# A change to a kernel

A Trainium2 kernel in Tile. Each change is traced through the code before it is run; then its result is given, and at the end why.

## The inputs

From the reference program:

~~~python
D_MODEL = 2048
BATCH = 1
SEQ = 256
DEPTH = 1
CHUNK = 64
SB_HEADS = 8
SB_HEAD_DIM = 128
SB_WIDTH = SB_HEADS * SB_HEAD_DIM
Q_BLOCK = 128
SGU_GROUPS = 8
SGU_GROUP_DIM = 128
SGU_WIDTH = SGU_GROUPS * SGU_GROUP_DIM
SGU_BLOCK = 128
N_BRANCHES = 2
IN_COLS = 3 * SB_WIDTH + 2 * SGU_WIDTH + N_BRANCHES * D_MODEL
N_GROUPS = 4
EXPERTS_PER_GROUP = 8
N_EXPERTS = N_GROUPS * EXPERTS_PER_GROUP
TOP_K_INNER = 2
D_EXPERT = 512
EXPERT_BLOCK = 128
LN_EPS = 1e-5
DEEPNORM_ALPHA = (2.0 * DEPTH) ** 0.25
DEEPNORM_BETA = (8.0 * DEPTH) ** -0.25
kernel_name = "chunk_causal_hybrid_sb_sgu_hmoe_deepnorm"
_drawn_inputs = setup_inputs
def setup_inputs(seed: int = 0) -> dict:
    key = jax.random.key(seed)
    ks = jax.random.split(key, 24)
    f32 = jnp.float32
    d = D_MODEL
    def nrm(k, shape, scale):
        return jax.random.normal(k, shape, f32) * scale
    return {
        "x": nrm(ks[0], (BATCH, SEQ, d), 1.0),
        "c": nrm(ks[1], (BATCH, d), 1.0),
        "w_ada": nrm(ks[2], (DEPTH, d, 6 * d), d ** -0.5),
        "b_ada": nrm(ks[3], (DEPTH, 6 * d), 0.01),
        "w_in": nrm(ks[4], (DEPTH, d, IN_COLS), d ** -0.5),
        "sgu_w": nrm(ks[5], (DEPTH, SGU_GROUPS, SGU_BLOCK, SGU_BLOCK), 0.5 * SGU_BLOCK ** -0.5),
        "sgu_b": 1.0 + nrm(ks[6], (DEPTH, SGU_GROUPS, SGU_BLOCK), 0.02),
        "sgu_ln_g": 1.0 + nrm(ks[7], (DEPTH, SGU_WIDTH), 0.02),
        "sgu_ln_b": nrm(ks[8], (DEPTH, SGU_WIDTH), 0.02),
        "w_proj_a": nrm(ks[9], (DEPTH, SB_WIDTH, d), SB_WIDTH ** -0.5),
        "w_proj_b": nrm(ks[10], (DEPTH, SGU_WIDTH, d), SGU_WIDTH ** -0.5),
        "w_out": nrm(ks[11], (DEPTH, d, d), DEEPNORM_BETA * d ** -0.5),
        "ln1_g": 1.0 + nrm(ks[12], (DEPTH, d), 0.02),
        "ln1_b": nrm(ks[13], (DEPTH, d), 0.02),
        "w_group": nrm(ks[14], (DEPTH, d, N_GROUPS), d ** -0.5),
        "b_group": nrm(ks[15], (DEPTH, N_GROUPS), 0.01),
        "w_router": nrm(ks[16], (DEPTH, d, N_EXPERTS), d ** -0.5),
        "b_router": nrm(ks[17], (DEPTH, N_EXPERTS), 0.01),
        "w_gate": nrm(ks[18], (DEPTH, N_EXPERTS, d, D_EXPERT), d ** -0.5),
        "w_up": nrm(ks[19], (DEPTH, N_EXPERTS, d, D_EXPERT), d ** -0.5),
        "w_down": nrm(ks[20], (DEPTH, N_EXPERTS, D_EXPERT, d), DEEPNORM_BETA * D_EXPERT ** -0.5),
        "ln2_g": 1.0 + nrm(ks[21], (DEPTH, d), 0.02),
        "ln2_b": nrm(ks[22], (DEPTH, d), 0.02),
    }
def setup_inputs(seed=0):
    import zlib
    import numpy as np
    out = dict(_drawn_inputs(seed))
    spreads = {}
    factors = {'b_ada': 4.654,
     'sgu_b': 8.0,
     'sgu_ln_g': 36.078,
     'sgu_ln_b': 36.112,
     'b_group': 64.0,
     'b_router': 19.984,
     'ln2_g': 7.489,
     'ln2_b': 7.803}
    for name, (base, spread) in spreads.items():
        noise = np.random.default_rng([zlib.crc32(name.encode()), seed]).standard_normal(out[name].shape)
        drawn = base * np.exp(spread * noise) if base else spread * noise
        out[name] = __import__('jax').numpy.asarray(drawn.astype(out[name].dtype))
    for name, factor in factors.items():
        out[name] = (out[name] * factor).astype(out[name].dtype)
    return out
~~~

## The kernel

This version passes the check below. Parts that the changes do not touch are left out, as marked.

~~~python
import math
from contextlib import ExitStack
import concourse.bass as bass
import concourse.tile as tile
from concourse import mybir
from concourse._compat import with_exitstack
F32 = mybir.dt.float32
F32R = mybir.dt.float32r
I32 = mybir.dt.int32
AF = mybir.ActivationFunctionType
ALU = mybir.AluOpType
AX = mybir.AxisListType
D = 2048
KT = 16
NT = 2
T = 256
H = 8
G = 8
NE = 32
EPS = 1e-5
ALPHA = 2.0 ** 0.25
FAR = 1000.0
NST = 4
NW = 6
NM8 = 8
NMORE = 2
ADA3 = (2, 1, 0, 0, 1, 1, 0, 1, 1, 1)
ADAM = (1, 1, 1, 1, 1, 1, 1, 1, 2, 1, 1, 1, 1, 1, 1, 1)
ADAO = (1, 1, 1, 1)
PACE0 = (2, 2, 0, 0, 0, 0, 0, 0, 0, 0)
PACE1 = (1, 1, 1, 0, 1, 1, 1, 2, 1, 0)
PACE2 = (0, 2, 2, 1, 1, 0, 1, 1, 1, 0)
# ... lines 33 to 38 stand in the diff
    nc = tc.nc
    E = mybir.EngineType
    ctx.enter_context(tc.manual_schedule(engines={E.SP, E.Pool}))
    cp = ctx.enter_context(tc.tile_pool(name="consts", bufs=1))
    wk = ctx.enter_context(tc.tile_pool(name="work", bufs=1))
    ps = ctx.enter_context(tc.tile_pool(name="psum", bufs=1, space=bass.MemoryType.PSUM))
    V, S, P, TE = nc.vector, nc.scalar, nc.gpsimd, nc.tensor
    def m8(name, dt=F32):
        return wk.tile([128, D], dt, name=name, tag="m8", bufs=NM8)
    def w8(name, dt=F32):
        return wk.tile([128, D], dt, name=name, tag="w", bufs=NW)
    def k4(name, dt=F32):
        return wk.tile([128, 1024], dt, name=name, tag="k4", bufs=1)
    def k2(name, dt=F32):
        return wk.tile([128, 512], dt, name=name, tag="k2", bufs=4)
    def k1(name, dt=F32):
        return wk.tile([128, 256], dt, name=name, tag="k1", bufs=5)
    def pa(name):
        return ps.tile([128, 512], F32, name=name, tag="pa", bufs=4)
    def pb(name):
        return ps.tile([128, 512], F32, name=name, tag="pb", bufs=4)
    def blocks(t, n=4):
        return [t[:, 512 * i:512 * (i + 1)] for i in range(n)]
    def row_bcast(v):
        return bass.AP(tensor=v.tensor, offset=v.offset, ap=[[0, 128], [1, D]])
    ring = [cp.tile([128, D], F32, name=f"ring{i}") for i in range(NST)]
    at = [0]
    def chunk(src, cond=None):
        t = ring[at[0] % len(ring)]
        at[0] += 1
        dst = t if len(src.shape) == 2 else t.rearrange("p (a b) -> p a b", a=src.shape[1])
        if cond is None:
            nc.sync.dma_start(dst, src)
        else:
            nc.sync.dma_start(dst, src, cond=cond)
        return t
    cact = cp.tile([128, KT], F32, name="cact")
    S.dma_start(cact, c_t)
    bcol = cp.tile([128, 6 * KT], F32, name="bcol")
    S.dma_start(bcol, b_adac)
    brc = cp.tile([36, 1], F32, name="brc")
    S.dma_start(brc, b_r)
    lnc = cp.tile([128, 2, G], F32, name="lnc")
    S.dma_start(lnc, sgu_ln)
    wr = cp.tile([128, KT, 36], F32, name="wr")
    S.dma_start(wr, w_r)
    l1c = cp.tile([128, 3, KT], F32, name="l1c")
    S.dma_start(l1c[:, 0:2], ln1_c)
    ones = cp.tile([128, 128], F32, name="ones")
    V.memset(ones, 1.0)
    V.memset(l1c[:, 2:3], 1.0)
    before = cp.tile([128, 128], F32, name="before")
    P.affine_select(before, ones, [[1, 128]], ALU.is_gt, 0.0, base=0, channel_multiplier=-1)
    notbefore = cp.tile([128, 128], F32, name="notbefore")
    V.tensor_scalar(notbefore, before, -1.0, 1.0, op0=ALU.mult, op1=ALU.add)
    ident = cp.tile([128, 128], F32, name="ident")
    P.affine_select(ident, ones, [[1, 128]], ALU.is_equal, 0.0, base=0, channel_multiplier=-1)
    quart = cp.tile([128, 1], F32, name="quart")
    V.memset(quart, 0.0)
    for r in range(4):
        V.memset(quart[32 * r:32 * r + 1], 1.0)
    eps = cp.tile([128, 1], F32, name="eps")
    V.memset(eps, EPS)
    desc = cp.tile([128, 8], F32, name="desc")
    P.iota(desc, pattern=[[-1, 8]], base=8, channel_multiplier=0, allow_small_or_imprecise_dtypes=True)
    slotc = cp.tile([128, 11], F32, name="slotc")
    V.memset(slotc, -1.0)
    for r in range(4):
        P.iota(slotc[32 * r:32 * r + 32, 0:1], pattern=[[0, 1]], base=0, channel_multiplier=1,
               allow_small_or_imprecise_dtypes=True)
    for h in range(2):
        P.iota(slotc[64 * h:64 * h + 64, 1 + h:9:2], pattern=[[64, 4]], base=32, channel_multiplier=1,
               allow_small_or_imprecise_dtypes=True)
        P.iota(slotc[64 * h:64 * h + 64, 9 + h:10 + h], pattern=[[0, 1]], base=0, channel_multiplier=1,
# ... lines 113 to 120 stand in the diff
    ecol = cp.tile([32, 2], F32, name="ecol")
    P.iota(ecol, pattern=[[0, 2]], base=0, channel_multiplier=1, allow_small_or_imprecise_dtypes=True)
    V.memset(erow[:, 0:1], 1e6)
    V.memset(ecol[0:1, 1:2], 1e6)
    csg = cp.tile([128, KT], F32, name="csg")
    S.activation(csg, cact, AF.Silu)
    V.tensor_scalar(bcol[:, KT:2 * KT], bcol[:, KT:2 * KT], 1.0, None, op0=ALU.add)
    V.tensor_scalar(bcol[:, 4 * KT:5 * KT], bcol[:, 4 * KT:5 * KT], 1.0, None, op0=ALU.add)
    def stats(parts, name):
        st = wk.tile([128, 4, 6], F32, name=f"st_{name}", tag="st", bufs=4)
        for i, p in enumerate(parts):
            V.bn_stats(st[:, i], p)
        return moments(st, len(parts), name)
    def moments(st, n, name):
        mv = wk.tile([128, 4], F32, name=f"mv_{name}", tag="mv", bufs=4)
        V.bn_aggr(mv[:, 0:2], st[:, :n])
        S.activation(mv[:, 3:4], mv[:, 1:2], AF.Sqrt, bias=eps)
# ... lines 138 to 140 left out
    def turn_x():
        X = []
        for n in range(NT):
            t = m8(f"x{n}")
            nc.sync.dma_start(t, x[n * 128:(n + 1) * 128])
            X.append(t)
        for n in range(NT):
            mv = stats(blocks(X[n]), f"x{n}")
            V.tensor_scalar(X[n], X[n], mv[:, 0:1], mv[:, 2:3], op0=ALU.subtract, op1=ALU.mult)
        for kp in range(8):
            pt = pb(f"pt{kp}")
            for k in range(2):
                for n in range(NT):
                    TE.transpose(pt[:, k * 256 + n * 128:k * 256 + (n + 1) * 128],
                                 X[n][:, (2 * kp + k) * 128:(2 * kp + k + 1) * 128], ident)
            S.copy(nT[kp // 4][:, (kp % 4) * 512:(kp % 4 + 1) * 512], pt)
    def split(w):
        wh, wl = w8("wh", F32R), w8("wl", F32R)
        S.copy(wh, w)
        V.tensor_sub(wl, w, wh)
        return wh, wl
    def split_out(dh, dl, src):
        S.copy(dh, src)
        V.tensor_sub(dl, src, dh)
    def mm3(acc, lh, ll, rh, rl, first, last):
        TE.matmul(acc, lh, rh, start=first, stop=False)
        TE.matmul(acc, lh, rl, start=False, stop=False)
        TE.matmul(acc, ll, rh, start=False, stop=last)
    big = wk.tile([128, KT * SLOTS], F32R, name="hT", tag="big", bufs=1)
    hh, hl = big[:, :2 * D], big[:, 2 * D:4 * D]
    def hT(part, kt, c0=0, c1=256):
        return part[:, kt * 256 + c0:kt * 256 + c1]
    w_at = [0]
    def in_chunk():
        i = w_at[0]
        w_at[0] += 1
        return split(chunk(w_in[i]))
    def row_part(accs, parts, kts, w, c0, first, last):
        wh, wl = parts
        for k, kt in enumerate(kts):
            s = slice(k * w + c0, k * w + c0 + 512)
# ... lines 182 to 184 left out
    def col_part(accs, parts, kts, w, c0):
        wh, wl = parts
        for t in range(4):
            for k, kt in enumerate(kts):
                s = slice(k * w + c0 + t * 128, k * w + c0 + (t + 1) * 128)
# ... lines 190 to 194 left out
        for kt in range(KT):
# ... lines 196 to 199 left out
    def ada_part(v, src, k0, wd):
        pg = pb(f"pg{v}")
        comp = k2(f"comp{v}")[:, :wd]
        for i, a in enumerate(src):
            w = chunk(a)
            for k in range(D // wd):
                kt = D // wd * i + k
                col, ws = csg[:, kt:kt + 1], w[:, wd * k:wd * (k + 1)]
# ... lines 208 to 240 left out
    def in_stage(kts):
        w = D // len(kts)
        first, last = kts[0] == 0, kts[-1] == KT - 1
        for kt in kts:
# ... lines 245 to 247 left out
        for dst in (None, sut, qT, kT_, vtv):
            for g in range(2):
                c0 = g * 512 % w
# ... lines 251 to 264 left out
    gate1, gate2 = [None], [None]
# ... lines 266 to 304 left out
    def grow(extra):
        nonlocal ring
        r = at[0] % len(ring)
        ring = ring[r:] + ring[:r] + extra
        at[0] = 0
    def shrink(gone):
        nonlocal ring
        r = at[0] % len(ring)
        ring = [t for t in ring[r:] + ring[:r] if not any(t is g for g in gone)]
        at[0] = 0
# ... lines 315 to 328 left out
    nc.sync.dma_start(bsg, bass.AP(tensor=sgu_b.tensor, offset=sgu_b.offset, ap=[[0, 128], [1, 1024]]))
# ... lines 330 to 393 left out
    def head_sum(b):
        for i in range(2):
            zs, sp = tall[b][i], tall[b][2 + i]
# ... lines 397 to 419 left out
    heads.enter_context(tc.manual_schedule(engines={E.PE, E.Activation, E.DVE}))
# ... lines 421 to 441 left out
    for sg in kept:
# ... lines 443 to 446 left out
    def mT(part, kt, c0=0, c1=256):
# ... lines 448 to 458 left out
        for b, (oh, ol, sg) in enumerate(((oah, oal, sa), (obh, obl, sb))):
# ... lines 460 to 468 left out
    big = wk.tile([128, KT * SLOTS], F32, name="tl", tag="big", bufs=1)
    t_ = [big[:, n * D:(n + 1) * D] for n in range(NT)]
# ... lines 471 to 482 left out
    st1 = [wk.tile([128, 4, 6], F32, name=f"st_t{n}", tag="st", bufs=4) for n in range(NT)]
    def residual(g, n, acc):
        s = slice(g * 512, (g + 1) * 512)
        y = k2("yt")
        V.tensor_mul(y, acc, g1[:, s])
        V.scalar_tensor_tensor(t_[n][:, s], t_[n][:, s], ALPHA, y, op0=ALU.mult, op1=ALU.add)
        V.bn_stats(st1[n][:, g], t_[n][:, s])
    plT = pb("plT")[:36, :256]
    def turn(kp):
        pt = pb(f"ptr{kp}")
        for k in range(2):
            for n in range(NT):
                TE.transpose(pt[:, k * 256 + n * 128:k * 256 + (n + 1) * 128],
                             t_[n][:, (2 * kp + k) * 128:(2 * kp + k + 1) * 128], ident)
        tT = k2("tT")
        S.copy(tT, pt)
        return tT
    def route(kp, tT):
        for k in range(2):
            kt = 2 * kp + k
            TE.matmul(plT, wr[:, kt], tT[:, k * 256:(k + 1) * 256], start=kt == 0, stop=kt == KT - 1)
    c4 = cp.tile([36, 4], F32, name="c4")
    rowc = cp.tile([128, 4, 36], F32, name="rowc")
    def fold_shift():
        pr0 = pb("pr0")
        for kt in range(KT):
            TE.matmul(pr0[:36, 0:1], wr[:, kt], cols["sh2"][:, kt:kt + 1], start=kt == 0, stop=kt == KT - 1)
        V.tensor_add(c4[:, 3:4], pr0[:36, 0:1], brc)
        V.tensor_mul(wr, wr, cols["sc2"][:, :, None].to_broadcast([128, KT, 36]))
    def fold_scale():
        pr1 = pb("pr1")
        for kt in range(KT):
            TE.matmul(pr1[:36, 0:3], wr[:, kt], l1c[:, :, kt], start=kt == 0, stop=kt == KT - 1)
        V.tensor_copy(c4[:, 0:3], pr1[:36, 0:3])
        V.tensor_mul(wr, wr, l1c[:, 1, :, None].to_broadcast([128, KT, 36]))
    def fold_rows():
        prc = pb("prc")
        for i in range(4):
            TE.transpose(prc[:, i * 64:i * 64 + 36], c4[:, i:i + 1].to_broadcast([36, 128]), ident[:36, :36])
        V.tensor_copy(rowc, prc[:, :256].rearrange("p (i e) -> p i e", i=4)[:, :, :36])
    for g in range(4):
        accs = [pa(f"y{g}{n}") for n in range(NT)]
        for q in range(4):
            wh, wl = split(chunk(w_o[g * 4 + q]))
            for n in range(NT):
                for k in range(4):
                    kt = 4 * q + k
                    s = slice(k * 512, (k + 1) * 512)
                    mm3(accs[n], mT(mh, kt, n * 128, n * 128 + 128), mT(ml, kt, n * 128, n * 128 + 128),
                        wh[:, s], wl[:, s], kt == 0, kt == KT - 1)
# ... lines 533 to 542 left out
                route(kp, turn(kp))
    ctx.enter_context(tc.manual_schedule(engines={E.PE, E.Activation, E.DVE}))
    xa = [w8(f"xa{n}") for n in range(NT)]
    nh = [m8(f"nh{n}", F32R) for n in range(NT)]
    nl = [m8(f"nl{n}", F32R) for n in range(NT)]
    nst = at[0] % NST
    ring = ring[nst:] + ring[:nst]
    ring += [w8(f"ringw{i}") for i in range(4)] + [m8(f"ringm{i}") for i in range(4)]
    at[0] = 0
    def sources(e):
        return [w_gu[e, c] for c in range(8)] + [w_down[e, j * 128:(j + 1) * 128] for j in range(4)]
    def load(src, cond=None, new=()):
        t = [chunk(a, None if c in new else cond) for c, a in enumerate(src)]
        return t[:8], t[8:]
    def some(i):
        return nc.sync.value_load(cnt[:1, CS + i:CS + i + 1], min_val=0, max_val=T) > 0
    def load_place(i):
        e = nc.sync.value_load(cnt[:1, ES + i:ES + i + 1], min_val=0, max_val=NE - 1)
        return load([a.rearrange("a p c -> (a p) c") for a in sources(bass.ds(e, 1))], some(i), (8, 9) if i == 1 else ())
    first_weights = load(sources(0))
    sc = [None, None]
    def norm_a(n, mv):
        V.scalar_tensor_tensor(xa[n], t_[n], mv[:, 0:1], l1g, op0=ALU.subtract, op1=ALU.mult)
        c = wk.tile([128, 8], F32, name=f"sc{n}", tag=f"sc{n}")
        V.scalar_tensor_tensor(xa[n], xa[n], mv[:, 2:3], l1b, op0=ALU.mult, op1=ALU.add, accum_out=c[:, 0:1])
        V.tensor_scalar(c[:, 1:2], c[:, 0:1], -1.0 / D, None, op0=ALU.mult)
        V.scalar_tensor_tensor(c[:, 6:7], mv[:, 0:1], -1.0, mv[:, 2:3], op0=ALU.mult, op1=ALU.mult)
        sc[n] = (mv, c)
    def norm_b(n):
        c = sc[n][1]
        S.activation(nh[n], xa[n], AF.Square, bias=c[:, 1:2], accum_out=c[:, 2:3])
        S.activation(c[:, 3:4], c[:, 2:3], AF.Sqrt, bias=eps, scale=1.0 / D)
    def norm_c(n):
        mv, c = sc[n]
        V.reciprocal(c[:, 4:5], c[:, 3:4])
        V.tensor_mul(c[:, 5:6], c[:, 1:2], c[:, 4:5])
    def normed(n, dst):
        c = sc[n][1]
        S.activation(dst, xa[n], AF.Identity, bias=c[:, 5:6], scale=c[:, 4:5])
    def part(n):
        mv, c = sc[n]
        V.scalar_tensor_tensor(tmp[:, n], rowc[:, 1], c[:, 6:7], rowc[:, 0], op0=ALU.mult, op1=ALU.add)
        V.scalar_tensor_tensor(tmp[:, n], rowc[:, 2], c[:, 1:2], tmp[:, n], op0=ALU.mult, op1=ALU.add)
        V.scalar_tensor_tensor(lg[:, n], pl[:, n * 64:n * 64 + 36], mv[:, 2:3], tmp[:, n], op0=ALU.mult, op1=ALU.add)
    def rt(shape, name):
        return wk.tile([128] + shape, F32, name=name, tag=name)
    lg = rt([NT, 36], "lg")
    pp = rt([2, NT, NE], "pp")
    rw = rt([2, NT, NE], "rw")
    tmp = pp.rearrange("p a n e -> p (a n e)")[:, :NT * 36].rearrange("p (n e) -> p n e", n=NT)
# ... lines 593 to 595 left out
    mvs.append(moments(st1[1], 4, "t1"))
# ... lines 597 to 601 left out
    lT = k1("lT")
    S.copy(lT[:36], plT)
    pl = pb("pl")
    for n in range(NT):
        TE.transpose(pl[:, n * 64:n * 64 + 36], lT[:36, n * 128:(n + 1) * 128], ident[:36, :36])
    ioslot = k2("ioslot")
    P.iota(ioslot, pattern=[[1, 512]], base=0, channel_multiplier=0, allow_small_or_imprecise_dtypes=True)
    norm_b(0)
    norm_a(1, mvs[1])
    norm_b(1)
    norm_c(0)
    part(0)
    part(1)
    c = sc[0][1]
    V.tensor_scalar(t_[0], xa[0], c[:, 1:2], c[:, 4:5], op0=ALU.add, op1=ALU.mult)
    norm_c(1)
    normed(0, nh[0])
# ... lines 619 to 626 stand in the diff
    def first_max(vals, w, name):
        m = rt([NT, 1], name + "m")
        V.tensor_reduce(m, vals, axis=AX.X, op=ALU.max)
        oh = rt([NT, w], name + "o")
        V.tensor_tensor(oh, vals, m.to_broadcast([128, NT, w]), op=ALU.is_equal)
        V.tensor_mul(oh, oh, desc[:, None, :w].to_broadcast([128, NT, w]))
        f = rt([NT, 1], name + "f")
        V.tensor_reduce(f, oh, axis=AX.X, op=ALU.max)
        V.tensor_tensor(oh, oh, f.to_broadcast([128, NT, w]), op=ALU.is_equal)
        return m, oh
    gl = lg[:, :, 0:4]
    gm, go = first_max(gl, 4, "g")
    gob = go[:, :, :, None].to_broadcast([128, NT, 4, 8])
    el = rw[:, 0].rearrange("p n (g e) -> p n g e", g=4)
    V.tensor_mul(el, lg[:, :, 4:36].rearrange("p n (g e) -> p n g e", g=4), gob)
    ig = rt([NT, 8], "ig")
    V.tensor_reduce(ig, el.rearrange("p n g e -> p n e g"), axis=AX.X, op=ALU.add)
    m1, o1 = first_max(ig, 8, "e1")
    ig2 = rt([NT, 8], "ig2")
    V.scalar_tensor_tensor(ig2, o1, -1e30, ig, op0=ALU.mult, op1=ALU.add)
    m2, o2 = first_max(ig2, 8, "e2")
    ee = rt([2, NT, NE], "ee")
    for k, o in ((0, o1), (1, o2)):
        V.tensor_tensor(ee[:, k].rearrange("p n (g e) -> p n g e", g=4), gob,
                        o[:, :, None, :].to_broadcast([128, NT, 4, 8]), op=ALU.mult)
    V.tensor_add(eh[:, 0:2], ee[:, 0], ee[:, 1])
    pcn = pb("pcn")[:NE, :128]
    for n in range(NT):
        TE.matmul(pcn, eh[:, n], ones, start=n == 0, stop=n == NT - 1)
    cntT = k1("cntT")[:NE, :128]
    V.tensor_copy(cntT, pcn)
    pk = pb("pk")
    TE.matmul(pk[:, :96], before, eh.rearrange("p a e -> p (a e)"), start=True, stop=False, skip_group_check=True)
    TE.matmul(pk[:, 32:64], ones, eh[:, 0], start=False, stop=False, skip_group_check=True)
    TE.matmul(pk[:, :96], cntT, before[:NE, None, :NE].to_broadcast([NE, 3, NE]), start=False, stop=True,
              skip_group_check=True)
    for n in range(NT):
        TE.matmul(pk[:, 96:128], ones, eh[:, n], start=n == 0, stop=n == NT - 1, skip_group_check=True)
    ge = rt([NT, 4], "ge")
    V.tensor_tensor(ge, gl, gm.to_broadcast([128, NT, 4]), op=ALU.subtract)
    S.activation(ge, ge, AF.Exp)
    w2 = rt([NT, 1], "w2")
    V.tensor_sub(w2, m2, m1)
    S.activation(w2, w2, AF.Exp)
    for n in range(NT):
        S.activation(xa[n], xa[n], AF.Copy, scale=ALPHA)
    pos = pk[:, :64].rearrange("p (n e) -> p n e", n=NT)
    for k in range(2):
        V.tensor_mul(pp[:, k], ee[:, k], pos)
    p2 = rt([2, NT], "p2")
    V.tensor_reduce(p2, pp, axis=AX.X, op=ALU.add)
    hot = k4("hot", F32R)
    for n in range(NT):
        ht = k2("ht")
# ... lines 681 to 696 stand in the diff
    V.scalar_tensor_tensor(kc[:, 0:1], cntT[:, 0:1], float(NE), ecol[:, 1:2], op0=ALU.mult, op1=ALU.subtract)
    V.tensor_tensor(srt[:, 0], pk[:NE, 64:96], ident[:NE, :NE], op=ALU.mult)
    V.tensor_scalar(kr, kr, kc[:, 0:1], None, op0=ALU.is_gt)
    V.tensor_reduce(kc[:, 2:3], srt[:, 0], axis=AX.X, op=ALU.add)
    V.tensor_reduce(kc[:, 1:2], kr, axis=AX.X, op=ALU.add)
    for j, v in ((1, kc[:, 2:3]), (0, cntT[:, 0:1]), (2, ecol[:, 0:1])):
        V.tensor_scalar(srt[:, j], place, kc[:, 1:2], v, op0=ALU.is_equal, op1=ALU.mult)
# ... lines 704 to 712 stand in the diff
        for n in range(NT):
            TE.matmul(pg, nh[n][:, s], hot[:, n * 512:(n + 1) * 512], start=n == 0, stop=False)
            TE.matmul(pg, nl[n][:, s], hot[:, n * 512:(n + 1) * 512], start=False, stop=n == NT - 1)
        if kt % 2:
            V.tensor_scalar(xs[:, kt, :512], pg, cols["sc2"][:, kt:kt + 1], cols["sh2"][:, kt:kt + 1], op0=ALU.mult,
                            op1=ALU.add)
        else:
            S.activation(xs[:, kt, :512], pg, AF.Identity, bias=cols["sh2"][:, kt:kt + 1],
                         scale=cols["sc2"][:, kt:kt + 1])
    rwe = k2("rwe")
    rwT = k2("rwT")
    def weights():
        pg_ = rt([NT, 1], "pgrp")
        V.tensor_reduce(pg_, ge, axis=AX.X, op=ALU.add)
        V.reciprocal(pg_, pg_)
        w1 = rt([NT, 1], "w1")
        V.tensor_scalar(w1, w2, 1.0, None, op0=ALU.add)
# ... lines 730 to 732 left out
        V.tensor_mul(pp[:, 0], ee[:, 0], w1.to_broadcast([128, NT, NE]))
        V.tensor_mul(pp[:, 1], ee[:, 1], w2.to_broadcast([128, NT, NE]))
        V.tensor_add(rw[:, 1], pp[:, 0], pp[:, 1])
        far = rt([NT, NE], "far")
        V.tensor_scalar(far, eh[:, 0:2], -FAR, FAR, op0=ALU.mult, op1=ALU.add)
        V.tensor_tensor(far, far, first[:, None, :].to_broadcast([128, NT, NE]), op=ALU.subtract)
        V.tensor_tensor(rw[:, 0], pos, far, op=ALU.add)
    def weights_turned():
        prt = pb("prt")
        for a in range(2):
            for n in range(NT):
                TE.transpose(prt[:32, a * 256 + n * 128:a * 256 + (n + 1) * 128], rw[:, a, n], ident)
        V.tensor_copy(rwe[:32], prt[:32, :])
        pro = pb("pro")
        TE.matmul(pro[:32], srt[:, 3], rwe[:32], start=True, stop=True)
        V.tensor_copy(rwT[:32], pro[:32, :])
    misc, y4 = m8("misc"), m8("y4")
    g64 = misc[:, :1024].rearrange("p (b c) -> p b c", b=2)
    xnb = [misc[:, 1024 + 512 * i:1536 + 512 * i].rearrange("p (k s) -> p k s", k=KT) for i in range(2)]
    ring[8:8] = [m8(f"ringl{i}") for i in range(2)]
    at[0] = 0
    def gate2_halves():
        for b in range(2):
            for h in range(2):
                j = 2 * b + h
                for r in range(2):
                    S.copy(g64[64 * h + 32 * r:64 * h + 32 * r + 32, b], gate2[0][32 * j:32 * j + 32, :])
    P.memset(y4, 0.0)
    xw = k4("xw").rearrange("p (k s) -> p k s", k=KT)
    def slot_rows(psl, col, sl=None):
        sl = k1("sl") if sl is None else sl
# ... lines 764 to 838 stand in the diff
        if rep == 128:
            lhs = lhs.to_broadcast([32, 128])
        else:
            t = k1("selt")[:32, :128]
            V.tensor_copy(t.rearrange("p (e s) -> p e s", s=rep), lhs[:, :, None].to_broadcast([32, c1 - c0, rep]))
            lhs = t
        TE.matmul(psl, lhs, rwT[:32], start=True, stop=True)
# ... lines 846 to 853 stand in the diff
        if c == 2:
# ... lines 855 to 910 stand in the diff
                s = xa[n][:, 512 * b:512 * (b + 1)]
# ... lines 912 to 957 stand in the diff
    V.scalar_tensor_tensor(mv[:, 1], m12[:, 0], 1.0 / D, nsh, op0=ALU.mult, op1=ALU.add)
    V.tensor_scalar(mv[:, 0], m12[:, 0], 1.0 / D, None, op0=ALU.mult)
    V.tensor_mul(mv[:, 1], mv[:, 1], mv[:, 1])
    V.scalar_tensor_tensor(mv[:, 2], m12[:, 1], 1.0 / D, mv[:, 1], op0=ALU.mult, op1=ALU.subtract)
    S.activation(mv[:, 3], mv[:, 2], AF.Sqrt, bias=eps)
    for n in range(NT):
        for b in range(4):
            t = xa[n][:, 512 * b:512 * (b + 1)]
            V.scalar_tensor_tensor(t, t, mv[:, 0, n:n + 1], l2g[b], op0=ALU.subtract, op1=ALU.mult)
            if n == 0 and b == 0:
                V.reciprocal(mv[:, 3], mv[:, 3])
            V.scalar_tensor_tensor(t, t, mv[:, 3, n:n + 1], l2b[b], op0=ALU.mult, op1=ALU.add)
            if b % 2:
                nc.sync.dma_start(out[n * 128:(n + 1) * 128, 512 * b - 512:512 * (b + 1)],
                                  xa[n][:, 512 * b - 512:512 * (b + 1)])
def _lay(i):
# ... lines 974 to 977 left out
    def turned(c0, n):
        return w[:, c0:c0 + n * 128].reshape(16, 128, n, 128).transpose(2, 1, 0, 3).reshape(n, 128, 2048)
    def rows(m, c0, n):
        return m[:, c0:c0 + n * 512].reshape(4, 4, 128, n, 512).transpose(3, 0, 2, 1, 4).reshape(n * 4, 128, 2048)
# ... lines 982 to 984 left out
    first = np.stack([rows(w, c, 1) for c in (4096, 4608, 3072, 3584, 0, 512, 1024, 1536, 2048, 2560)], 1)[1:]
# ... lines 986 to 989 left out
    gu = np.stack([a("w_gate")[0], a("w_up")[0]], 2)
    gu = gu.reshape(32, 8, 2, 128, 2, 512).transpose(0, 1, 3, 2, 4, 5).reshape(32, 8, 128, 2048)
# ... lines 992 to 996 left out
    arrays = dict(
        x=a("x")[0], c_t=a("c")[0].reshape(16, 128).T, w_ada1=wa1, w_ada2=wa2, b_ada=a("b_ada")[0],
        b_adac=a("b_ada")[0].reshape(96, 128).T, w_in=w_in,
        sgu_wt=a("sgu_w")[0].transpose(2, 0, 1), sgu_b=a("sgu_b")[0],
        sgu_ln=np.stack([a("sgu_ln_g")[0], a("sgu_ln_b")[0]]).reshape(2, 8, 128).transpose(2, 0, 1),
        w_pr=pr, w_o=rows(a("w_out")[0], 0, 4), w_r=w_r,
        b_r=np.concatenate([a("b_group")[0], a("b_router")[0]])[:, None], w_gu=gu, w_down=a("w_down")[0],
        ln1_c=np.stack([a("ln1_b")[0].reshape(16, 128), a("ln1_g")[0].reshape(16, 128)]).transpose(2, 0, 1),
        ln1_g=a("ln1_g")[0], ln1_b=a("ln1_b")[0], ln2_g=a("ln2_g")[0], ln2_b=a("ln2_b")[0])
    return {n: np.ascontiguousarray(v) for n, v in arrays.items()}
def kernel(**inputs):
# ... lines 1008 to 1011 left out
    args = [nc.dram_tensor(n, v.shape, mybir.dt.from_np(v.dtype), kind="ExternalInput").ap()
            for n, v in arrays.items()]
    args.append(nc.dram_tensor("out_0", (256, 2048), F32, kind="ExternalOutput").ap())
# ... lines 1015 to 1018 left out
~~~

## The check

Each version is built for the chip and then run in the instruction-level simulator with its race detector on. The run must end, and the outputs must be finite and agree with the reference within bounds. A version can fail by a data race, a semaphore race, a deadlock, NaN or inf, wrong values, a read of memory that it has not written, or a refusal by the build. The simulator fills memory that was never written with NaN and refuses most reads of bytes that still belong to an earlier tile. Tile gives a tile its slot at its first write; tiles of one tag take their slots in the order in which the code first writes them, while other ready work may be reordered; a deadlock over slots is found when the kernel is built. The race detector takes semaphore waits and drains, with what follows from them, as order. Queue order serves between TensorE's matmuls and transposes, except in the row-tile case below; on another engine it does not order a compute instruction's write after an earlier compute instruction's read, whatever the distance. It also counts as data races, when nothing orders them, two engines on one PSUM bank and 32-partition quadrant, reads included; two matmuls from different row tiles of one tiling mode into one bank and quadrant; and two Pool instructions in which different Q7 cores both read or both write the same 16 partitions, the cores being counted from each operand's start partition. A wait on an engine's compute instruction covers its earlier compute instructions. Most reads of SBUF or PSUM bytes last written under another tensor's name are refused, padding included.

## Change 1, to the kernel above

~~~diff
--- before.py
+++ after.py
@@ -33,6 +33,7 @@
 PACE3 = (1, 1, 2, 0, 2, 0, 1, 1, 1, 0)
 HEADA = (1,) * 8
 SLOTS = 512 + 64
+WIDE = range(2, 26, 4)
 @with_exitstack
 def trunk_kernel(ctx, tc, x, c_t, w_ada1, w_ada2, b_ada, b_adac, w_in, sgu_wt, sgu_b, sgu_ln, w_pr, w_o, w_r, b_r,
                  w_gu, w_down, ln1_c, ln1_g, ln1_b, ln2_g, ln2_b, out):
@@ -113,8 +114,9 @@
                allow_small_or_imprecise_dtypes=True)
     place = cp.tile([32, NE], F32, name="place")
     V.memset(place[:, 0:1], NE - 1.0)
-    for c0, c1, st, base in ((1, 17, 2, 8), (2, 18, 2, 0), (17, 32, 1, 16)):
-        P.iota(place[:, c0:c1:st], pattern=[[1, (c1 - c0) // st]], base=base, channel_multiplier=0,
+    for c0, c1, st, base, by in ((1, 2, 1, 6, 1), (2, 26, 4, 0, 1), (3, 27, 4, 7, 3), (4, 27, 4, 8, 3), (5, 27, 4, 9, 3),
+                                 (26, 32, 1, 25, 1)):
+        P.iota(place[:, c0:c1:st], pattern=[[by, (c1 - c0 + st - 1) // st]], base=base, channel_multiplier=0,
                allow_small_or_imprecise_dtypes=True)
     erow = cp.tile([32, NE], F32, name="erow")
     P.iota(erow, pattern=[[1, NE]], base=0, channel_multiplier=0, allow_small_or_imprecise_dtypes=True)
@@ -619,8 +621,6 @@
     normed(1, nh[1])
     normed(1, t_[1])
     for n in range(NT):
-        P.tensor_sub(nl[n], t_[n], nh[n])
-    for n in range(NT):
         V.scalar_tensor_tensor(lg[:, n], lg[:, n], sc[n][1][:, 4:5], rowc[:, 3], op0=ALU.mult, op1=ALU.add)
     eh = rt([3, NE], "eh")
     V.memset(eh[:, 2:3], 0.0)
@@ -681,16 +681,10 @@
         V.tensor_scalar(ht, ioslot, p2[:, 0, n:n + 1], None, op0=ALU.is_equal)
         V.scalar_tensor_tensor(hot[:, n * 512:(n + 1) * 512], ioslot, p2[:, 1, n:n + 1], ht, op0=ALU.is_equal,
                                op1=ALU.add)
-    cnt = cp.tile([128, 5 * NE + 1], I32, name="cnt")
-    CS, FS, ES = 2 * NE + 1, 3 * NE + 1, 4 * NE + 1
-    V.tensor_copy(cnt[:, :NE], pk[:, 96:128])
-    V.tensor_copy(cnt[:, NE + 1:CS], pk[:, 64:96])
+    cnt = cp.tile([128, 5 * NE + 7], I32, name="cnt")
+    CS, FS, ES, LS, AS, VM, WS = 0, NE, 2 * NE, 3 * NE, 4 * NE, 5 * NE, 5 * NE + 1
     first = rt([NE], "first")
     V.tensor_copy(first, pk[:, 64:96])
-    mc = rt([1], "mc")
-    V.tensor_reduce(mc, pk[:, 96:128], axis=AX.X, op=ALU.max)
-    V.scalar_tensor_tensor(mc, pk[:, 96:97], 64.0, mc, op0=ALU.add, op1=ALU.max)
-    V.tensor_copy(cnt[:, NE:NE + 1], mc)
     kr, kc = bcol[:32, :NE], bcol[:32, NE:NE + 4]
     srt = notbefore[:32].rearrange("p (a e) -> p a e", a=4)
     V.scalar_tensor_tensor(kr, pk[:NE, 96:128], float(NE), erow, op0=ALU.mult, op1=ALU.subtract)
@@ -704,9 +698,24 @@
     V.tensor_scalar(srt[:, 3], place, kc[:, 1:2], None, op0=ALU.is_equal)
     psrt = pb("psrt")
     TE.matmul(psrt[:, :96], ones[:NE], srt[:, 0:3].rearrange("p a e -> p (a e)"), start=True, stop=True)
-    V.tensor_copy(cnt[:, CS:], psrt[:, :96])
+    V.tensor_copy(cnt[:, :3 * NE], psrt[:, :96])
+    V.tensor_scalar(cnt[:, WS:WS + 6], psrt[:, NE + 2:NE + 26:4], 32.0, 512.0, op0=ALU.add, op1=ALU.min)
     xs = wk.tile([128, KT, SLOTS], F32, name="xs", tag="big", bufs=1)
     P.memset(xs[:, :, 512:], 0.0)
+    def low(i):
+        for n in range(NT):
+            s = slice(512 * i, 512 * (i + 1))
+            V.tensor_sub(nl[n][:, s], t_[n][:, s], nh[n][:, s])
+    def left_over():
+        lv = pp[:, 0]
+        V.tensor_scalar(lv[:, 0], cnt[:, CS:CS + NE], 32.0, None, op0=ALU.is_gt)
+        V.memset(lv[:, 0, 2:26:4], 0.0)
+        V.tensor_scalar(lv[:, 1], cnt[:, CS:CS + NE], 96.0, None, op0=ALU.is_gt)
+        V.tensor_copy(cnt[:, LS:LS + NE], lv[:, 0])
+        V.tensor_add(lv[:, 1], lv[:, 1], lv[:, 0])
+        V.tensor_copy(cnt[:, AS:AS + NE], lv[:, 1])
+        V.tensor_reduce(lv[:, 0, 0:1], lv[:, 1], axis=AX.X, op=ALU.max)
+        V.tensor_copy(cnt[:, VM:VM + 1], lv[:, 0, 0:1])
     def gather(kt):
         pg = pb("pgat")
         s = slice(kt * 128, (kt + 1) * 128)
@@ -764,75 +773,69 @@
         V.tensor_scalar(sl, psl[:, :256], slotc[:, col:col + 1], None, op0=ALU.is_equal)
         V.tensor_mul(sl, sl, psl[:, 256:])
         return sl
-    def add_rows(sl, y, done=None):
+    def add_rows(sl, y):
         for n in range(NT):
             for j in range(4):
                 po = pb("po")
                 TE.matmul(po, sl(j)[:, n * 128:(n + 1) * 128], y(j), start=True, stop=True)
                 s = xa[n][:, 512 * j:512 * (j + 1)]
                 V.tensor_add(s, s, po)
-                if done:
-                    done(n, j, s)
-    def expert(gu, dn, narrow=None, wide=None, before_c=None, own=None):
-        if wide:
-            pw = pa("pguw")
-        if narrow:
-            pn = pa("pgun")
+    def act(p, w, own=None):
+        sg, hb, hbT = [own[:, 256 * i:256 * (i + 1)] for i in range(3)] if own is not None else \
+            (k1("sg"), k1("hb"), k1("hbT"))
+        S.activation(sg[:, :w], p[:, :w], AF.Silu)
+        V.tensor_mul(hb[:, :w], sg[:, :w], p[:, w:2 * w])
+        pt = pa("ptr")
+        for i in range(w // 128):
+            TE.transpose(pt[:, i * 128:(i + 1) * 128], hb[:, i * 128:(i + 1) * 128], ident)
+        S.copy(hbT[:, :w], pt[:, :w])
+        return hbT
+    def gate_up(gu, c, k):
+        return gu[c].rearrange("p (k a f) -> p k a f", k=2, a=2)[:, k]
+    def narrow(gu, dn, rows, el, before_c=None, between=None):
+        pn = pa("pgun")
         for c in range(8):
-            w = gu[c].rearrange("p (k a f) -> p k a f", k=2, a=2)
             if before_c:
                 before_c(c)
             for k in range(2):
                 kt = 2 * c + k
-                st, sp = kt == 0, kt == KT - 1
-                if narrow:
-                    for j in range(4):
-                        TE.matmul(pn[32 * j:32 * j + 32, :256].rearrange("p (a f) -> p a f", a=2), narrow[0][:, kt],
-                                  w[:, k, :, 128 * j:128 * (j + 1)], start=st, stop=sp)
-                if wide:
-                    for j in range(2):
-                        TE.matmul(pw[64 * j:64 * j + 64, :].rearrange("p (a f) -> p a f", a=2), xw[:, kt],
-                                  w[:, k, :, 256 * j:256 * (j + 1)], start=st, stop=sp)
-        def act(p, w):
-            sg, hb, hbT = [own[0][:, 256 * i:256 * (i + 1)] for i in range(3)] if own else \
-                (k1("sg"), k1("hb"), k1("hbT"))
-            S.activation(sg[:, :w], p[:, :w], AF.Silu)
-            V.tensor_mul(hb[:, :w], sg[:, :w], p[:, w:2 * w])
-            pt = pa("ptr")
-            for i in range(w // 128):
-                TE.transpose(pt[:, i * 128:(i + 1) * 128], hb[:, i * 128:(i + 1) * 128], ident)
-            S.copy(hbT[:, :w], pt[:, :w])
-            return hbT
-        if narrow:
-            hn = act(pn, 128)
-            pdn = pa("pdn")
-        if wide:
-            hw = act(pw, 256)
-            pdw = [pa(f"pdw{b}") for b in range(2)]
-        def down(j, n):
-            return dn[j][:, 512 * n:512 * (n + 1)]
+                w = gate_up(gu, c, k)
+                for j in range(4):
+                    TE.matmul(pn[32 * j:32 * j + 32, :256].rearrange("p (a f) -> p a f", a=2), rows[:, kt],
+                              w[:, :, 128 * j:128 * (j + 1)], start=kt == 0, stop=kt == KT - 1)
+        hn = act(pn, 128)
+        pdn = pa("pdn")
         for j in range(4):
-            if narrow:
-                for n in range(4):
-                    TE.matmul(pdn[32 * n:32 * n + 32, :], hn[:, 32 * j:32 * j + 32], down(j, n), start=j == 0, stop=j == 3)
-            if wide:
-                l = hw[:, (j % 2) * 128 + 64 * (j // 2):(j % 2) * 128 + 64 * (j // 2) + 64]
-                for n in range(4):
-                    TE.matmul(pdw[n // 2][64 * (n % 2):64 * (n % 2) + 64, :], l, down(j, n), start=j == 0, stop=j == 3)
-        if narrow:
-            el = narrow[1]
             for n in range(4):
-                V.tensor_mul(y4[32 * el:32 * el + 32, 512 * n:512 * (n + 1)], pdn[32 * n:32 * n + 32, :],
-                             gate2[0][32 * n:32 * n + 32, :])
-        if wide:
-            ys = []
-            for b in range(2):
-                y = own[1][:, 512 * b:512 * (b + 1)] if own else k2("yw")
-                V.tensor_mul(y, pdw[b], g64[:, b])
-                ys.append(y)
-            psl = wide[0]()
-            sl = [slot_rows(psl, wide[1] + h, own and own[0][:, 1024 + 256 * h:1280 + 256 * h]) for h in range(2)]
-            add_rows(lambda j: sl[j % 2], lambda j: ys[j // 2])
+                TE.matmul(pdn[32 * n:32 * n + 32, :], hn[:, 32 * j:32 * j + 32], dn[j][:, 512 * n:512 * (n + 1)],
+                          start=j == 0, stop=j == 3)
+        if between:
+            between()
+        for n in range(4):
+            V.tensor_mul(y4[32 * el:32 * el + 32, 512 * n:512 * (n + 1)], pdn[32 * n:32 * n + 32, :],
+                         gate2[0][32 * n:32 * n + 32, :])
+    def wide(gu, dn, rows, col, own=None):
+        psl = rows()
+        sl = [slot_rows(psl, col + h, own and own[0][:, 1024 + 256 * h:1280 + 256 * h]) for h in range(2)]
+        pw = pa("pguw")
+        for kt in range(KT):
+            w = gate_up(gu, kt // 2, kt % 2)
+            for j in range(2):
+                TE.matmul(pw[64 * j:64 * j + 64, :].rearrange("p (a f) -> p a f", a=2), xw[:, kt],
+                          w[:, :, 256 * j:256 * (j + 1)], start=kt == 0, stop=kt == KT - 1)
+        hw = act(pw, 256, own and own[0])
+        pdw = [pb(f"pdw{b}") for b in range(2)]
+        for j in range(4):
+            l = hw[:, (j % 2) * 128 + 64 * (j // 2):(j % 2) * 128 + 64 * (j // 2) + 64]
+            for n in range(4):
+                TE.matmul(pdw[n // 2][64 * (n % 2):64 * (n % 2) + 64, :], l, dn[j][:, 512 * n:512 * (n + 1)],
+                          start=j == 0, stop=j == 3)
+        ys = []
+        for b in range(2):
+            y = own[1][:, 512 * b:512 * (b + 1)] if own else k2("yw")
+            V.tensor_mul(y, pdw[b], g64[:, b])
+            ys.append(y)
+        add_rows(lambda j: sl[j % 2], lambda j: ys[j // 2])
     def sel_rows(c0, c1, rep):
         psl = pb("psl")
         lhs = ident[:32, c0:c1]
@@ -846,8 +849,11 @@
         return psl
     def rows0(c):
         if c == 0:
+            low(0)
             gather(0)
             gather(1)
+        if c in (0, 2, 4):
+            low(c // 2 + 1)
         if c < 7:
             gather(2 * c + 2)
             gather(2 * c + 3)
@@ -855,56 +861,55 @@
             weights()
         if c == 5:
             weights_turned()
-    def leftovers(vm):
-        r, own = ring[2:], ring[:2]
-        def rest(e, t, rows, i):
-            off = 32 + 64 * i
-            f = nc.vector.value_load(cnt[:1, bass.ds(e + NE + 1, 1)], min_val=0, max_val=512 - off - 1)
-            V.tensor_copy(xw, xs[:, :, bass.ds(f + off, 64)])
-            expert(t[:8], t[8:], None, (rows, 1 + 2 * i), own=own)
-        with tc.If(vm > 96):
-            v0 = nc.values_load(cnt[:1, 0:1], min_val=0, max_val=T)
-            with tc.If(v0 > 32):
-                for t, src in zip(r, sources(0)):
-                    nc.sync.dma_start(t, src)
-                rest(0, r, lambda: sel_rows(0, 1, 128), 0)
-            with tc.For_i(0, NE, 1) as e:
-                ve = nc.values_load(cnt[:1, bass.ds(e, 1)], min_val=0, max_val=T)
-                with tc.If(ve > 96):
-                    for t, src in zip(r, sources(bass.ds(e, 1))):
-                        nc.sync.dma_start(t, src.rearrange("a p c -> (a p) c"))
-                    rc = wk.tile([128, 2, NT], F32, name="rc", tag="rc")
-                    V.tensor_copy(rc, rw[:, :, :, bass.ds(e, 1)].rearrange("p a n e -> p a (n e)"))
-                    def rows():
-                        psl = pb("pslf")
-                        for n in range(NT):
-                            for a in range(2):
-                                TE.transpose(psl[:, a * 256 + n * 128:a * 256 + (n + 1) * 128],
-                                             rc[:, a, n:n + 1].to_broadcast([128, 128]), ident)
-                        return psl
-                    rest(e, r, rows, 1)
-                    with tc.If(ve > 160):
-                        rest(e, r, rows, 2)
-                        with tc.If(ve > 224):
-                            rest(e, r, rows, 3)
-            for n in range(NT):
-                for b in range(4):
-                    s = xa[n][:, 512 * b:512 * (b + 1)]
-                    V.tensor_reduce(s12[:, 0, n, b:b + 1], s, axis=AX.X, op=ALU.add)
-                    squares(n, b, s, pb("sq"))
-    expert(*first_weights, (xs[:, :, :32], 0), before_c=rows0)
+        if c == 6:
+            left_over()
+    def leftovers():
+        r, own = ring, (y4, misc[:, 1024:])
+        with tc.For_i(0, NE, 1) as i:
+            va = nc.values_load(cnt[:1, bass.ds(i + AS, 1)], min_val=0, max_val=2)
+            with tc.If(va > 0):
+                es = nc.sync.value_load(cnt[:1, bass.ds(i + ES, 1)], min_val=0, max_val=NE - 1)
+                for t, src in zip(r, sources(bass.ds(es, 1))):
+                    nc.sync.dma_start(t, src.rearrange("a p c -> (a p) c"))
+                ev = nc.vector.value_load(cnt[:1, bass.ds(i + ES, 1)], min_val=0, max_val=NE - 1)
+                rc = wk.tile([128, 2, NT], F32, name="rc", tag="rc")
+                V.tensor_copy(rc, rw[:, :, :, bass.ds(ev, 1)].rearrange("p a n e -> p a (n e)"))
+                def rows():
+                    psl = pb("pslf")
+                    for n in range(NT):
+                        for a in range(2):
+                            TE.transpose(psl[:, a * 256 + n * 128:a * 256 + (n + 1) * 128],
+                                         rc[:, a, n:n + 1].to_broadcast([128, 128]), ident)
+                    return psl
+                def rest(j):
+                    off = 32 + 64 * j
+                    f = nc.vector.value_load(cnt[:1, bass.ds(i + FS, 1)], min_val=0, max_val=512 - off - 1)
+                    V.tensor_copy(xw, xs[:, :, bass.ds(f + off, 64)])
+                    wide(r[:8], r[8:], rows, 1 + 2 * j, own=own)
+                vl = nc.values_load(cnt[:1, bass.ds(i + LS, 1)], min_val=0, max_val=1)
+                with tc.If(vl > 0):
+                    rest(0)
+                vc = nc.values_load(cnt[:1, bass.ds(i + CS, 1)], min_val=0, max_val=T)
+                with tc.If(vc > 96):
+                    rest(1)
+                    with tc.If(vc > 160):
+                        rest(2)
+                        with tc.If(vc > 224):
+                            rest(3)
+        for n in range(NT):
+            for b in range(4):
+                s = xa[n][:, 512 * b:512 * (b + 1)]
+                V.tensor_reduce(s12[:, 0, n, b:b + 1], s, axis=AX.X, op=ALU.add)
+                squares(n, b, s, pb("sq"))
+    narrow(*first_weights, xs[:, :, :32], 0, before_c=rows0)
     gate2_halves()
-    l2r = wr.rearrange("p k e -> p (k e)")[:8, :512]
-    S.dma_start(l2r[0:4], ln2_g.rearrange("(r c) -> r c", r=4))
-    S.dma_start(l2r[4:8], ln2_b.rearrange("(r c) -> r c", r=4))
     s12 = bcol[:, 40:56].rearrange("p (a n b) -> p a n b", a=2, n=NT)
     nsh = bcol[:, 56:58]
     for n in range(NT):
         V.tensor_scalar(nsh[:, n:n + 1], sc[n][1][:, 1:2], ALPHA, None, op0=ALU.mult)
     def squares(n, b, s, to):
         S.activation(to, s, AF.Square, bias=nsh[:, n:n + 1], accum_out=s12[:, 1, n, b:b + 1])
-    def add_four(q):
-        sl = slot_rows(sel_rows(4 * q, 4 * q + 4, 32), 0)
+    def add_four(sl):
         for n in range(NT):
             for b in range(4):
                 po = pb("po")
@@ -912,46 +917,49 @@
                 TE.matmul(po, sl[:, n * 128:(n + 1) * 128], y4[:, 512 * b:512 * (b + 1)], start=True, stop=True)
                 V.scalar_tensor_tensor(s, po, 1.0, s, op0=ALU.mult, op1=ALU.add, accum_out=s12[:, 0, n, b:b + 1])
                 squares(n, b, s, po)
-    for i in range(1, NE):
-        q, el = i // 4, i % 4
+    ENG = (E.PE, E.Activation, E.DVE)
+    def at_place(i, sl=None):
         gu, dn = load_place(i)
         f = nc.gpsimd.value_load(cnt[:1, FS + i:FS + i + 1], min_val=0, max_val=512)
         P.tensor_copy(xnb[i % 2], xs[:, :, bass.ds(f, 32)])
-        narrow = (xnb[i % 2], el)
-        v = nc.values_load(cnt[:1, CS + i:CS + i + 1], engines=(E.PE, E.Activation, E.DVE), min_val=0, max_val=T)
-        if el == 0:
-            vq = v
-        def rows_from(r):
-            f = nc.vector.value_load(cnt[:1, FS + i:FS + i + 1], min_val=0, max_val=512 - r - 1)
-            V.tensor_copy(xw, xs[:, :, bass.ds(f + r, 64)])
-        def its_rows():
-            return sel_rows(i, i + 1, 128)
-        with tc.If(v > 32) as many:
-            with tc.If(v > 64) as most:
-                rows_from(32)
-                expert(gu, dn, narrow, (its_rows, 1))
-            with most.Else():
-                rows_from(0)
-                V.memset(y4[32 * el:32 * el + 32], 0.0)
-                expert(gu, dn, None, (its_rows, 9))
-        with many.Else():
-            with tc.If(v > 0):
-                expert(gu, dn, narrow)
-        if i == 3:
-            add_four(0)
-        elif el == 3:
-            with tc.If(vq > 0):
-                add_four(q)
-    vm = nc.values_load(cnt[:1, NE:NE + 1], min_val=0, max_val=T + 64)
+        if i not in WIDE:
+            narrow(gu, dn, xnb[i % 2], i % 4)
+            return
+        f = nc.gpsimd.value_load(cnt[:1, WS + i // 4:WS + i // 4 + 1], min_val=32, max_val=512)
+        P.tensor_copy(xw, xs[:, :, bass.ds(f, 64)])
+        v = nc.values_load(cnt[:1, CS + i:CS + i + 1], engines=ENG, min_val=0, max_val=T)
+        def more_rows():
+            with tc.If(v > 32):
+                wide(gu, dn, lambda: sel_rows(i, i + 1, 128), 1)
+        narrow(gu, dn, xnb[i % 2], i % 4, between=more_rows)
+    def group(q):
+        for i in range(max(1, 4 * q), 4 * q + 3):
+            at_place(i)
+        sl = slot_rows(sel_rows(4 * q, 4 * q + 4, 32), 0)
+        at_place(4 * q + 3)
+        add_four(sl)
+    l2 = []
+    def load_l2():
+        nonlocal ring
+        for v in (ln2_g, ln2_b):
+            l2.append(chunk(row_bcast(v)))
+        r = at[0] % len(ring)
+        ring = ring[r:] + ring[:r - 2]
+        at[0] = 0
+    for q in range(8):
+        if q == 7:
+            load_l2()
+        if q < 6:
+            group(q)
+            continue
+        v = nc.values_load(cnt[:1, CS + 4 * q:CS + 4 * q + 1], min_val=0, max_val=T)
+        with tc.If(v > 0, label=f"four{q}"):
+            group(q)
+    vm = nc.values_load(cnt[:1, VM:VM + 1], min_val=0, max_val=2)
     S.activation(dummy, eps, AF.Sqrt)
-    leftovers(vm)
-    def l2_rows(pool, r):
-        p = [pool("l2") for b in range(4)]
-        for b in range(4):
-            TE.matmul(p[b], ident[:8, r + b:r + b + 1].to_broadcast([8, 128]), l2r, start=True, stop=True)
-        return p
-    l2g = l2_rows(pa, 0)
-    l2b = l2_rows(pb, 4)
+    with tc.If(vm > 0, label="left"):
+        leftovers()
+    l2g, l2b = [blocks(t) for t in l2]
     m12 = bcol[:, 58:62].rearrange("p (a n) -> p a n", a=2)
     V.tensor_reduce(m12, s12, axis=AX.X, op=ALU.add)
     mv = bcol[:, 64:72].rearrange("p (a n) -> p a n", a=4)
~~~

### Trace

1. The hunks.
- `WIDE = range(2, 26, 4)`: places 2, 6, 10, 14, 18, 22.
- `place` iotas: new rank map for columns 1 to 31.
- Pool `nl` subtraction removed.
- `cnt` grows to 167 columns with new offsets; `mc` removed.
- `cnt[:, :96]` and `WS` written from `psrt`; `low` and `left_over` added.
- `expert` split into `act`, `narrow`, `wide`; `pdw` moves from tag `pa` to `pb`; `psl` and `sl` move to the head of `wide`.
- `rows0` calls `low` and `left_over`.
- `leftovers` loops over places, with `own = (y4, misc[:, 1024:])`; `l2r` removed.
- `add_four(sl)`, `at_place`, `group`, `load_l2`; groups 6 and 7 under `If`; `l2g`, `l2b` come from ring tiles.

2. Is `place` a permutation? Column 1: count 1, rank 6. `2:26:4`: count (24+3)//4 = 6, ranks 0 to 5. `3:27:4`: 6 columns (3 to 23), ranks 7, 10, ..., 22. `4:27:4`: (23+3)//4 = 6 columns, ranks 8 to 23. `5:27:4`: (22+3)//4 = 6 columns (5 to 25), ranks 9 to 24. `26:32`: ranks 25 to 30. Column 0 holds 31. All 32 columns are written and every rank occurs once.

3. `cnt` writers. `V.tensor_copy(cnt[:, :3 * NE], psrt[:, :96])` fills CS, FS, ES in the `srt` order 0, 1, 2. `psrt[:, NE + 2:NE + 26:4]` is columns 34 to 54, six values, the starts of the `WIDE` places; `WS + i // 4` gives 161 to 166, inside 167. The `min` with 512 keeps `f + 64` within `SLOTS` = 576. `left_over` at c = 6 writes LS, AS, VM before any load of them. `lv = pp[:, 0]` is overwritten after `weights()` at c = 2 has read `pp`, a tracked dependency.

4. `nl`. `gather(kt)` reads columns `kt*128`. `low(0)` covers kt 0 to 3, used at c = 0; `low(1)` at c = 0 covers kt 4 to 7, first used at c = 1; `low(2)` at c = 2 precedes gather 8 at c = 3; `low(3)` at c = 4 precedes gather 12 at c = 5. `low` reads `t_`, tag `big` with `bufs=1`, which `xs` takes over. With one slot, `xs` gets it only after every reader of `t_`.

5. That order needs testing. `xs` is first written by `P.memset(xs[:, :, 512:], 0.0)` or by the gather evacuations. In the passing code the last reader of `t_` was the Pool subtraction, placed before all of them. Now `low(1)`, `low(2)`, `low(3)` read `t_[n]` later in program order. `t_` is `big[:, n * D:(n + 1) * D]` of tile `tl`, so `tl` is released only after `low(3)`.

6. The schedule is fixed by `ctx.enter_context(tc.manual_schedule(engines={E.PE, E.Activation, E.DVE}))`, entered before this section, with SP and Pool manual from the start. The name indicates program order on these engines. The skill's PSUM page states that the ScalarE and VectorE queues are strict FIFO. The VectorE stream at c = 0 is: `low(0)`, then gather(1)'s `V.tensor_scalar(xs[:, kt, :512], pg, ...)` for kt = 1, then `low(1)`, then the kt = 3 evacuation. The kt = 1 write needs the slot of `xs`. That slot needs the release of `tl`. The release needs `low(1)` to `low(3)`, which stand behind that write on VectorE. In program order this is a cycle: write kt = 1 → slot → release `tl` → `low(1)` → write kt = 1.

7. Would reordering of ready work break it? Suppose VectorE were free to hoist the `low` calls. `low(i)` needs only `t_`, `nh` and the `nl` slots; `nh` and `t_` are written earlier. Hoisted, all four `low` calls would finish, `tl` would be released and the gathers would go on. So the cycle exists only under kept order. The passing code enters `manual_schedule` for DVE at exactly this stretch, and the interleaving in `rows0` (`weights()` at c = 2, `weights_turned()` at c = 5) is written for kept order. Under it, `low(3)` at c = 4 also sits behind the `V.tensor_scalar` writes for kt = 1, 3, 5, 7, 9, all into `xs`. No printed line aliases `xs` onto `tl` by range: it is a new `wk.tile(..., name="xs", tag="big", bufs=1)`. The other readers of `t_` (`residual`, `norm_a`, `turn`) lie earlier and change nothing. The cycle stands, and a deadlock over slots is found at build.

8. PSUM tags. In `narrow` with `between`: `pa` holds `pn`, `ptr`, `pdn`; `pdn` stays live over the `If`, inside which `wide` takes `pw` and `ptr` from `pa`. Live at once: `pdn`, `pw`, `ptr`, three of four. `pb` in `wide`: `psl` is freed by `slot_rows`, then `pdw0`, `pdw1` are read into `ys` before the `po` tiles. Four slots suffice.

9. Tag `k1`, five slots. In `wide`: two `sl`, then `sg`, `hb`, `hbT` make five, with `hn` already consumed by the `pdn` matmuls before the `If`. `selt` and the group's `sl` are taken only before place `4q + 3`, which is never in `WIDE`; there `sl` plus three fit. `cntT` was last read before the experts. The count is tight but holds.

10. Unconditional `narrow`. `load_place` loads under `some(i)`; an empty place computes with stale ring contents. Ring tiles are all written? `(8, 9) if i == 1` forces the two late tiles, and `first_weights` fills the twelve others. Stale weights are finite, and an empty place has offset `FAR`, so its `sl` rows are zero. `xs` rows up to 544 are written.

11. `load_l2`. The ring has 14 tiles. After places 1 to 27, `at` is 324, 324 % 14 = 2; the two chunks take tiles 2 and 3; r = 4; `ring[4:] + ring[:2]` leaves twelve without them. Group 7 and `leftovers` use twelve sources on twelve tiles, so `l2g`, `l2b` survive. With group 6 skipped, the load stands outside both `If` blocks.

12. `leftovers` scratch. `y4` columns 0 to 767 and 1024 to 1535 serve `act` and `sl`; `misc[:, 1024:]` serves `ys` and leaves `g64` at columns 0 to 1023 intact. Place 0 with more than 32 rows sets LS, and ES at place 0 is expert 0, so the removed `v0` branch is covered. `WIDE` places have LS cleared and enter only above 96.

13. Weighing. Index maps, `cnt`, PSUM tags, ring and scratch close. The one fault is the slot cycle of steps 5 to 7: reads of `t_` in `low(1)` to `low(3)` follow VectorE writes into `xs`, which needs the single `big` slot. It arises at build, before any run, provided `manual_schedule` keeps VectorE's program order. The forecast is a deadlock.

Verdict before the run: it deadlocks (chance of passing: 14 in 100).

### Result

The version deadlocked.

~~~text
DeadlockException: Deadlock detected!
Tile xs_6529 (needed by I-6530, InstMemset from kernel.py::704) is waiting for a slot of tag 'big' of pool 'work' (bufs=1); all of that tag's slots are held by tl_5678.
If the tiles on a line above must be live at the same time, raise bufs= for their tag or give some of them another tag.
  line 1023, in kernel: with tile.TileContext(nc) as tc:
~~~

## Trying a fix

Steps 5 to 7 found it: `xs_6529` waits at `I-6530`, the Pool memset, for the one `big` slot held by `tl_5678`, which the later `low` calls still read. A repair must finish all four `low` calls before the first write of `xs`.

~~~diff
--- before.py
+++ after.py
@@ -701,10 +701,12 @@
     V.tensor_copy(cnt[:, :3 * NE], psrt[:, :96])
     V.tensor_scalar(cnt[:, WS:WS + 6], psrt[:, NE + 2:NE + 26:4], 32.0, 512.0, op0=ALU.add, op1=ALU.min)
-    xs = wk.tile([128, KT, SLOTS], F32, name="xs", tag="big", bufs=1)
-    P.memset(xs[:, :, 512:], 0.0)
     def low(i):
         for n in range(NT):
             s = slice(512 * i, 512 * (i + 1))
             V.tensor_sub(nl[n][:, s], t_[n][:, s], nh[n][:, s])
+    for i in range(4):
+        low(i)
+    xs = wk.tile([128, KT, SLOTS], F32, name="xs", tag="big", bufs=1)
+    P.memset(xs[:, :, 512:], 0.0)
     def left_over():
         lv = pp[:, 0]
@@ -850,9 +852,6 @@
     def rows0(c):
         if c == 0:
-            low(0)
             gather(0)
             gather(1)
-        if c in (0, 2, 4):
-            low(c // 2 + 1)
         if c < 7:
             gather(2 * c + 2)
~~~

All reads of `t_` now precede the write of `xs`, and the subtraction stays on VectorE. The `m8` tiles `nl` also come before `P.memset(y4, 0.0)`: two `nh`, two `nl` and four `ringm` fill eight slots, and `y4` takes one that the gathers free. In the old order `y4` came first, leaving nine tiles for eight slots. Left are the new `If` blocks and ring, never yet run, where a race could still show. Chance of passing: 70 in 100.

The patched version passed the check.

The run confirms that the patch clears the slot deadlock and the check; it was not run on a chip. It cures the fault, and gives up the interleaving of `low` with the gathers. "A repair must finish all four `low` calls" is too strong: that holds while `t_` and `xs` compete for the one slot; normalized rows in another tag would also end that contest, though not the shortage of `m8` slots. The count of nine `m8` tiles comes from the code and was not tested alone.

## Why change 1 failed

A tile that takes over a one-slot tag can be written only after the last read of the tile before it; the check's text gives a slot at first write, and `t_` is a view of `tl`. Before the change `P.tensor_sub(nl[n], t_[n], nh[n])` held that last read, ahead of all writes into `xs`. The VectorE half of the cycle follows from the code; the message does not name it.

On a chip. The build stops while the instructions are being ordered, so no program exists and nothing reaches a chip.

The trace in hindsight. Steps 5 and 6 decided it. The message names the Pool memset, one of the two first writers that step 5 lists; the VectorE links of step 6 rest on the code. Step 6 inferred that `manual_schedule` keeps program order, and the deadlock agrees with that. Step 13's "The one fault" is too narrow by the code: `P.memset(y4, 0.0)` stood ahead of the first writes of `nl`, so two `nh`, four `ringm`, `y4` and two `nl` wanted the eight `m8` slots. For the same reason step 7's hoisted `low` calls would not all have finished, and its "only under kept order" is false: `nl` comes after `y4` in the tag, and the memset of `y4` stands behind that of `xs` on Pool, whose order is fixed too. No run showed this second fault alone; the patched version removes both. Steps 10 and 11 took the ring size (12, then 14) without the left-out lines that call `grow` and `shrink`. The patched version keeps the code of steps 8 to 12, and it passed.

To carry over. When the last read of a tile is moved later, find the tile that takes over its slot (with `bufs=1` the next tile of the tag) and check that the moved read does not wait for a write into that tile, whether through the fixed order of an engine, through data or through the slots of another tag. If the moved line is also the first write of a tile, recount that tile's tag in the new order.
